# A change to a kernel

A Trainium2 kernel in Tile. Each change is traced through the code before it is run; then its result is given, and at the end why.

## The inputs

From the reference program:

~~~python
D_MODEL = 1024
BATCH = 1
SEQ = 256
DEPTH = 2
D_FF = 2816
CONV_K = 4
SSM_EXPAND = 2
SSM_INNER = SSM_EXPAND * D_MODEL
SSM_HEAD_DIM = 64
SSM_HEADS = SSM_INNER // SSM_HEAD_DIM
SSM_GROUPS = 4
SSM_STATE = 128
SSM_CONV_DIM = SSM_INNER + 2 * SSM_GROUPS * SSM_STATE
SSM_CHUNK = 128
DN_HEADS = 8
DN_HEAD_K = 128
DN_HEAD_V = 128
DN_K_DIM = DN_HEADS * DN_HEAD_K
DN_V_DIM = DN_HEADS * DN_HEAD_V
DN_CONV_DIM = 2 * DN_K_DIM + DN_V_DIM
DN_CHUNK = 64
IN_SPLIT_SIZES = (SSM_INNER, SSM_CONV_DIM, SSM_HEADS,
                  DN_CONV_DIM, DN_V_DIM, DN_HEADS, DN_HEADS,
                  D_MODEL, D_MODEL)
IN_DIM = sum(IN_SPLIT_SIZES)
EPS = 1e-6
kernel_name = "hybrid_ssd_gdn_macaron_trunk"
_drawn_inputs = setup_inputs
def setup_inputs(seed: int = 0) -> dict:
    key = jax.random.key(seed)
    k = jax.random.split(key, 23)
    f32 = jnp.float32
    def dense(kk, shape, fan_in):
        return jax.random.normal(kk, shape, f32) * fan_in ** -0.5
    def gain(kk, shape):
        return 1.0 + 0.02 * jax.random.normal(kk, shape, f32)
    def dt_bias(kk, shape):
        u = jax.random.uniform(kk, shape, f32)
        dt = jnp.exp(u * (math.log(0.1) - math.log(1e-3)) + math.log(1e-3))
        return dt + jnp.log(-jnp.expm1(-dt))
    def a_log(kk, shape):
        return jnp.log(jax.random.uniform(kk, shape, f32, 1.0, 16.0))
    L = DEPTH
    return {
        "x": jax.random.normal(k[0], (BATCH, SEQ, D_MODEL), f32),
        "ffn1_norm": gain(k[1], (L, D_MODEL)),
        "ffn1_w_in": dense(k[2], (L, D_MODEL, 2 * D_FF), D_MODEL),
        "ffn1_w_out": dense(k[3], (L, D_FF, D_MODEL), D_FF),
        "mix_norm": gain(k[4], (L, D_MODEL)),
        "w_in": dense(k[5], (L, D_MODEL, IN_DIM), D_MODEL),
        "ssm_conv_w": dense(k[6], (L, CONV_K, SSM_CONV_DIM), CONV_K),
        "ssm_conv_b": 0.02 * jax.random.normal(k[7], (L, SSM_CONV_DIM), f32),
        "ssm_dt_bias": dt_bias(k[8], (L, SSM_HEADS)),
        "ssm_a_log": a_log(k[9], (L, SSM_HEADS)),
        "ssm_d": 1.0 + 0.1 * jax.random.normal(k[10], (L, SSM_HEADS), f32),
        "ssm_norm": gain(k[11], (L, SSM_INNER)),
        "ssm_w_branch": dense(k[12], (L, SSM_INNER, D_MODEL), SSM_INNER),
        "dn_conv_w": dense(k[13], (L, CONV_K, DN_CONV_DIM), CONV_K),
        "dn_dt_bias": dt_bias(k[14], (L, DN_HEADS)),
        "dn_a_log": a_log(k[15], (L, DN_HEADS)),
        "dn_norm": gain(k[16], (L, DN_HEAD_V)),
        "dn_w_branch": dense(k[17], (L, DN_V_DIM, D_MODEL), DN_V_DIM),
        "w_out": dense(k[18], (L, D_MODEL, D_MODEL), D_MODEL),
        "ffn2_norm": gain(k[19], (L, D_MODEL)),
        "ffn2_w_in": dense(k[20], (L, D_MODEL, 2 * D_FF), D_MODEL),
        "ffn2_w_out": dense(k[21], (L, D_FF, D_MODEL), D_FF),
        "final_norm": gain(k[22], (D_MODEL,)),
    }
def setup_inputs(seed=0):
    import zlib
    import numpy as np
    out = dict(_drawn_inputs(seed))
    spreads = {}
    factors = {'ffn1_norm': 3.879,
     'ssm_conv_b': 2.948,
     'ssm_norm': 17.561,
     'dn_norm': 29.208,
     'ffn2_norm': 5.748,
     'final_norm': 7.957}
    for name, (base, spread) in spreads.items():
        noise = np.random.default_rng([zlib.crc32(name.encode()), seed]).standard_normal(out[name].shape)
        drawn = base * np.exp(spread * noise) if base else spread * noise
        out[name] = __import__('jax').numpy.asarray(drawn.astype(out[name].dtype))
    for name, factor in factors.items():
        out[name] = (out[name] * factor).astype(out[name].dtype)
    return out
~~~

## The kernel

This version passes the check below. Parts that the changes do not touch are left out, as marked.

~~~python
from contextlib import ExitStack, nullcontext
import concourse.bass as bass
import concourse.tile as tile
from concourse import mybir
from concourse._compat import with_exitstack
F32 = mybir.dt.float32
F32R = mybir.dt.float32r
I32 = mybir.dt.int32
AF = mybir.ActivationFunctionType
ALU = mybir.AluOpType
AX = mybir.AxisListType
PSUM = bass.MemoryType.PSUM
DRAM = bass.MemoryType.DRAM
P = 128
D = 1024
S = 256
DEPTH = 2
FF = 2816
EPS = 1e-6
KT = D // P
FC = FF // 256
GS = 4
LPW = 48 * 5 + 16 + 1
RPW = 112
CW = 7 * P
PRI = 400
NRAW = 5
NSPL = 5
PAIRS = tuple(range(FF // 256 - 1))
REST = tuple(p for p in range(FF // 256) if p not in PAIRS)
N_SUMS = 3 * len(PAIRS)
N_LATE = 3
EARLY = {4: 0, 8: 2, 12: 3, 16: 4}
AFTER = [1 + e * (2 * FC - 3) // (N_SUMS - N_LATE) for e in range(N_SUMS - N_LATE)] + [2 * (FC - 1)] * N_LATE
ORDER = """
z20 s z10 z11 s z21 s M k1 k0 q1 k2 k3 K10 q3 q0 K32 I v0 q2 I Q30 z30 v1 z31 v2 v3 V01 d0 d2 V23
I I d1 I I Q12 R b3/R b2/R b0/R R b1 R x00 R d3/R x01/R R P R R g10 g11 D0 E0 S0 x10 T0 D1 E1
x11 g12 o g13 S1 x20 T1 x21 N D2 E2 y S2 D3 E3 x30 x31 T2 g00 g01 g02 S3 g03 T3
""".split()
@with_exitstack
def trunk_kernel(ctx, tc, x, wst, wsm, norms, lpar, rpar, cst, out):
    nc = tc.nc
    V, A, G, PE = nc.vector, nc.scalar, nc.gpsimd, nc.tensor
    cpool = ctx.enter_context(tc.tile_pool(name="cpool", bufs=1))
    wpool = ctx.enter_context(tc.tile_pool(name="wpool", bufs=1))
    slots = ctx.enter_context(tc.tile_pool(name="slots", bufs=1))
    padp = ctx.enter_context(tc.tile_pool(name="padp", bufs=1))
    s2 = ctx.enter_context(tc.tile_pool(name="s2", bufs=9))
    sm = ctx.enter_context(tc.tile_pool(name="sm", bufs=1))
    padp.tile([P, 8], F32, name="pad")
    accp = ctx.enter_context(tc.tile_pool(name="accp", bufs=4, space=PSUM))
    trp = ctx.enter_context(tc.tile_pool(name="trp", bufs=2, space=PSUM))
    dram = ctx.enter_context(tc.tile_pool(name="dram", bufs=2, space=DRAM))
    def act(o, i, func=AF.Copy, **kw):
        return A.activation(out=o, in_=i, func=func, **kw)
    def tt(o, a, b, op):
        return V.tensor_tensor(out=o, in0=a, in1=b, op=op)
    def stt(o, a, s, b, op0, op1):
        return V.scalar_tensor_tensor(out=o, in0=a, scalar=s, in1=b, op0=op0, op1=op1)
    def ts(o, a, s1, op0, sc2=None, op1=None):
        if op1 is None:
            return V.tensor_scalar(out=o, in0=a, scalar1=s1, scalar2=None, op0=op0)
        return V.tensor_scalar(out=o, in0=a, scalar1=s1, scalar2=sc2, op0=op0, op1=op1)
    def f(ap):
        return ap.bitcast(F32)
    def tmp2(name):
        return s2.tile([P, 512], F32, tag="s2", name=name)
    turn = [0]
    def trb(name, side=None):
        if side is None:
            side = turn[0] % 2
            turn[0] += 1
        return trp.tile([P, 512], F32, tag=("tr", "tq")[side], name=name)
    def accb(name):
        return accp.tile([P, 512], F32, tag="acc", name=name)
    def small(shape, name, bufs=2):
        return sm.tile(shape, F32, tag=name, name=name, bufs=bufs)
    n_ffn = 2 + 2 * (FC - 1) + FC
    n_mix = (wst.shape[0] - 2 * DEPTH * n_ffn) // DEPTH
    def lower(w0, n):
        return (f"lower{n}", [w0 + q for q in PAIRS[2 * n : 2 * n + 2]])
    def ffn_stream(u0, first=()):
        out = [(kind, 2 * u0 + i) for i, kind in enumerate(first + ("half",) * (4 - len(first)))]
        j, w0 = 2 * u0 + 4, u0 + n_ffn - FC
        for i in range(2 * (FC - 1) + 1):
            if i < 2 * (FC - 1):
                out += [("half", j + 2 * i), ("half", j + 2 * i + 1)]
            out += [(f"sums{e % 3}", w0 + PAIRS[e // 3]) for e in range(N_SUMS) if AFTER[e] == i]
            if i in EARLY:
                out.append(lower(w0, EARLY[i]))
        for p in REST:
            out += [("half", 2 * (w0 + p)), ("half", 2 * (w0 + p) + 1)]
        out += [lower(w0, n) for n in range(len(PAIRS) // 2) if n not in EARLY.values()]
        return out
    stream, unit = [], 0
    for _ in range(DEPTH):
        stream += ffn_stream(unit)
        unit += n_ffn
        stream += [("half", j) for j in range(2 * unit, 2 * (unit + n_mix))]
        unit += n_mix
        stream += ffn_stream(unit, ("first0", "first1"))
        unit += n_ffn
    state = {"loaded": 0, "prepped": 0, "taken": 0, "last": None, "late": None, "hold": False, "bind": None, "middle": None, "pairs": 0}
    raws, halves, sums = {}, {}, {}
    def load(j):
        kind, u = stream[j]
        if kind in ("sums1", "sums2"):
            return
        if kind == "sums0":
            r = slots.tile([P, 4, 512], F32, tag=("sA", "sL")[state["pairs"] % 2], name="wpair")
            state["pairs"] += 1
            state["last"] = nc.sync.dma_start(r[:].rearrange("p b c -> p (b c)"), wst[u])
        else:
            r = wpool.tile([P, 1024], F32, tag="wraw", name="wraw", bufs=NRAW)
            if kind == "half" or kind.startswith("first"):
                state["last"] = nc.sync.dma_start(r[:], wst[u // 2, :, (u % 2) * 1024 : (u % 2 + 1) * 1024])
            else:
                for i, v in enumerate(u):
                    state["last"] = nc.sync.dma_start(r[:, i * 512 : (i + 1) * 512], wst[v, :, 1024:1536])
        raws[j] = r
    def prep(j):
        kind = stream[j][0]
        if kind in ("lower3", "lower4"):
            tags = ("y2", "y3") if kind == "lower3" else ("sI", "sG")
            hi, lo = (slots.tile([P, 1024], F32R, tag=t_, name="wlow") for t_ in tags)
        elif kind.startswith("first"):
            both = slots.tile([P, 2, 1024], F32R, tag=("sC", "sD")[int(kind[-1])], name="wfirst")
            hi, lo = both[:, 0], both[:, 1]
        elif kind.startswith("lower"):
            both = slots.tile([P, 2, 1024], F32R, tag=("sJ", "sB", "sH")[int(kind[-1])], name="wlow")
            hi, lo = both[:, 0], both[:, 1]
        else:
            hi = wpool.tile([P, 1024], F32R, tag="whi", name="whi", bufs=NSPL)
            lo = wpool.tile([P, 1024], F32R, tag="wlo", name="wlo", bufs=NSPL)
        halves[j] = (hi, lo)
        if not kind.startswith("sums"):
            r = raws.pop(j)
            state["hi"] = act(hi[:], r[:])
            tt(lo[:], r[:], f(hi[:]), ALU.subtract)
            return
        h2, l2 = (w[:].rearrange("p (b c) -> p b c", b=2) for w in (hi, lo))
        if kind == "sums0":
            sums["r"] = r = raws.pop(j)
            src = r[:, 0::3]
        else:
            src = sums["s"][:, 0 if kind == "sums1" else 1]
        act(h2, src)
        tt(l2, src, f(h2), ALU.subtract)
        r, sm_ = sums["r"], sums["s"]
        if kind == "sums0":
            tt(sm_[:, 0], r[:, 1:2].to_broadcast([P, 2, 512]), src, ALU.subtract)
        elif kind == "sums1":
            tt(sm_[:, 1, 0], sm_[:, 0, 0], r[:, 3], ALU.subtract)
            tt(sm_[:, 1, 1], r[:, 2], sm_[:, 1, 0], ALU.add)
    def ahead(key, n, fn):
        while state[key] < min(n, len(stream)):
            with ExitStack() as order:
                if fn is prep:
                    for ins in state["bind"] or ():
                        order.enter_context(tc.issue_after(ins.ins))
                fn(state[key])
            state[key] += 1
    def take():
        j = state["taken"]
        state["taken"] = j + 1
        ahead("loaded", j + NSPL + NRAW - 1, load)
        ahead("prepped", j + 1 if state["hold"] else j + NSPL, prep)
        return halves.pop(j)
    def rsqrt(o, v, shape):
        state["pow"] = G.tensor_tensor(out=o, in0=v, in1=mhalf[:, 0:1].to_broadcast(shape), op=ALU.pow)
    def norm_vec(i):
        nw = cpool.tile([P, D], F32, tag="nw", name="nw")
        with tc.issue_after(state["last"].ins):
            nc.sync.dma_start(nw[:], norms[i].partition_broadcast(P))
        return [nw[:, n * 512 : (n + 1) * 512] for n in range(2)]
    h = cpool.tile([P, 2, D], F32, name="h")
    cs = cpool.tile([P, CW], F32, name="cs")
    row = slots.tile([1, D], F32, tag="y0", name="row")
# ... lines 179 to 182 left out
    nc.sync.dma_start(cs[:, 0:P], cst[:, 0:P])
    ahead("loaded", 1, load)
    nc.sync.dma_start(h[:, 1, :], x[P : 2 * P, :])
    ahead("loaded", 4, load)
    ident = cs[:, 0:P]
    U = cs[:, P : 2 * P]
    UU = cs[:, P : 3 * P]
    LIMN = cs[:, 3 * P : 3 * P + 64]
    LIMT = cs[:, 3 * P + 64 : 4 * P]
    SEL = [cs[:, 4 * P : 5 * P], cs[:, 5 * P : 6 * P]]
    LAST = cs[:, 6 * P : 7 * P]
    mhalf = cpool.tile([P, 1], F32, name="mhalf")
# ... lines 195 to 197 left out
    one = slots.tile([1, P], F32, tag="y1", name="one")
    V.memset(one[:], 1.0)
    def idle(n, behind=None):
        ps = trb("idle", 1)
        with tc.issue_after(behind.ins) if behind else nullcontext():
            PE.matmul(ps[:, :n], zero[:, 0:P], zero[:, :n], start=True, stop=True)
    idle(256)
    nw0 = [accb("nw0")[:] for _ in range(2)]
    for n in range(2):
        ins = PE.matmul(nw0[n], one[:], row[:, n * 512 : (n + 1) * 512], start=True, stop=True)
    idle(512, ins)
    uTh = cpool.tile([P, KT, S], F32R, name="uTh")
    uTl = cpool.tile([P, KT, S], F32R, name="uTl")
    def rstd_of(t):
        ss = small([P, 2], "ss")
        for n in (1, 0) if t else (0, 1):
            junk = tmp2("junk")
            state["sq"] = act(
                junk[:], h[:, t, n * 512 : (n + 1) * 512], AF.Square, scale=1.0 / 32.0, accum_out=ss[:, n : n + 1]
            )
        z = small([P, 2], "zz")
        state["zz"] = ts(z[:, 0:1], ss[:, 0:1], ss[:, 1:2], ALU.add, EPS, ALU.add)
        rsqrt(z[:, 1:2], z[:, 0:1], [P, 1])
        return z[:, 1:2]
    def rms_chain(t, nw):
        r = rstd_of(t)
        hns = []
        for n in range(2):
            hn = tmp2("hn")
            ins = stt(hn[:], h[:, t, n * 512 : (n + 1) * 512], r, nw[n], ALU.mult, ALU.mult)
            hns.append(hn)
        return ins, hns
    def turn_in(t, hns, behind=None):
        for n in range(2):
            bank = trb("hnT", t)
            with tc.issue_after(behind.ins) if behind else nullcontext():
                for k in range(4):
                    ins = PE.transpose(bank[:, k * P : (k + 1) * P], hns[n][:, k * P : (k + 1) * P], ident)
            state["turned"] = ins
            oh = uTh[:, 4 * n : 4 * n + 4, t * P : (t + 1) * P]
            ol = uTl[:, 4 * n : 4 * n + 4, t * P : (t + 1) * P]
            bv = bank[:].rearrange("p (k t) -> p k t", k=4)
            done = [act(oh, bv), tt(ol, bv, f(oh), ALU.subtract)]
        return done
    def norm_in(nw, add, lead=2):
        for t in range(2):
            with tc.high_priority(offset=PRI):
                added = add(t)
                ins, hns = rms_chain(t, nw)
                if t == 1:
                    state["late"] = hns
                else:
                    square = state["sq"]
                    done = turn_in(t, hns, state["behind"])
            if t == 0:
                state["hold"], state["bind"] = False, (square, ins)
                ahead("prepped", state["taken"] + lead, prep)
                state["bind"] = done
            elif lead == 2:
                state["bind"] = added
                ahead("prepped", state["taken"] + 3, prep)
                state["bind"] = [state["zz"]]
    def first_norm(nw):
        with tc.high_priority(offset=PRI):
            done = turn_in(0, rms_chain(0, nw)[1])
            idle(512, state["turned"])
        with tc.issue_after(done[0].ins), tc.issue_after(done[1].ins):
            ahead("prepped", 1, prep)
        with tc.high_priority(offset=PRI), tc.issue_after(state["hi"].ins):
            ins, state["late"] = rms_chain(1, nw)
        with tc.issue_after(ins.ins):
            ahead("prepped", 2, prep)
    def mm3(ps, lh, ll, rh, rl, start, stop, shared=False):
        PE.matmul(ps, lh, rh, start=start, stop=False, skip_group_check=shared)
        PE.matmul(ps, lh, rl, start=False, stop=False, skip_group_check=shared)
        return PE.matmul(ps, ll, rh, start=False, stop=stop, skip_group_check=shared)
    def mm3w(ps, wh, wl, mh, ml, start, stop, shared=False):
        PE.matmul(ps, wh, mh, start=start, stop=False, skip_group_check=shared)
        PE.matmul(ps, wh, ml, start=False, stop=False, skip_group_check=shared)
        return PE.matmul(ps, wl, mh, start=False, stop=stop, skip_group_check=shared)
    def tok_half(ps, t, k0, w):
        wh, wl = w
        for kt in (k0, k0 + 1):
            cs_ = slice((kt - k0) * 512, (kt - k0 + 1) * 512)
            ts_ = slice(t * P, (t + 1) * P)
            ins = mm3(ps[t][:], uTh[:, kt, ts_], uTl[:, kt, ts_], wh[:, cs_], wl[:, cs_], kt == 0, kt == KT - 1)
        return ins
    def first_chunk(ps):
        state["hold"] = True
        ws = [take() for _ in range(3)]
        ins = tok_half(ps, 0, 0, ws[0])
        with tc.high_priority(offset=PRI):
            done = turn_in(1, state["late"], ins)
        state["late"] = None
        with tc.issue_after(done[0].ins):
            ws.append(take())
        state["hold"] = False
        ins = tok_half(ps, 0, 2, ws[1])
        with tc.issue_after(ins.ins):
            for t, q in ((0, 2), (1, 0), (1, 1), (1, 2), (0, 3), (1, 3)):
                tok_half(ps, t, 2 * q, ws[q])
    def tok_chunk(ps, ks):
        ws = [(k, take()) for k in ks[::2]]
        for t, (k0, w) in [(t, w) for t in range(2) for w in ws]:
            ins = tok_half(ps, t, k0, w)
            if state["late"] and k0 == 4:
                with tc.high_priority(offset=PRI):
                    turn_in(1, state.pop("late"), ins)
                state["late"] = None
        state["unit"] = ins
    def behind_unit():
        return tc.issue_after(state["unit"].ins)
    def chan_chunk(ps, between=None):
        ws = [take(), take()]
        for a in range(2):
# ... lines 313 to 317 left out
            for q in range(2):
                wh, wl = ws[q]
                for k in range(4):
# ... lines 321 to 327 left out
                        uTl[:, kt, :],
                        kt == 0,
                        kt == KT - 1,
                    )
        state["unit"] = ins
    def out_chunks(ps, stat, ks, last, group=1, split=False, fresh=True):
        for g0 in range(0, len(ks), group):
            kk = ks[g0 : g0 + group]
            ws = [(k, take()) for k in kk]
            if state["hold"]:
                ahead("prepped", state["taken"] + 2, prep)
            for t in range(2):
                order = [(k, n) for n in range(2) for k in range(len(kk))]
                if t == 1 and not split:
                    order = [(k, n) for k in range(len(kk)) for n in range(2)]
                for i, (k, n) in enumerate(order):
                    k, (wh, wl) = ws[k]
                    sh, sl = stat(k, t)
                    ins = mm3(
                        ps[t][n][:], sh, sl,
                        wh[:, n * 512 : (n + 1) * 512], wl[:, n * 512 : (n + 1) * 512],
                        k == 0 and fresh, k == last, not fresh,
                    )
                    if t == 1 and i == 5:
                        state["behind"] = ins
    def adder(po):
        def add(t):
            added = []
            for n in (1, 0) if t else (0, 1):
                hv = h[:, t, n * 512 : (n + 1) * 512]
                added.append(stt(hv, po[t][n][:], 0.5, hv, ALU.mult, ALU.add))
            return added
        return add
    def close(po, stat, n_k, nw):
        out_chunks(po, stat, list(range(2)), n_k - 1, group=2)
        out_chunks(po, stat, list(range(2, n_k - NSPL)), n_k - 1)
        state["hold"] = True
        out_chunks(po, stat, list(range(n_k - NSPL, n_k)), n_k - 1, group=NSPL)
        norm_in(nw, adder(po))
    def ffn(nxt):
        n_p, n_r = len(PAIRS), len(REST)
        sums["s"] = slots.tile([P, 2, 2, 512], F32, tag="sB", name="sums")
        kept = [slots.tile([P, 2 * n_r + n_p // 2, S], F32R, tag=t_, name="gh") for t_ in ("sE", "sF")]
# ... lines 371 to 373 left out
        def split(k, bv):
            act(gh[:, k : k + 2], bv)
            tt(gl[:, k : k + 2], bv, f(gh[:, k : k + 2]), ALU.subtract)
        blk = {}
        def blocks(p):
            blk[p] = slots.tile([P, 7, P], F32, tag=("y0", "y1")[PAIRS.index(p) % 2], name="blk")
            return blk[p][:, 0:2], blk[p][:, 4::2]
        def block_sums(p):
            x, i = blk.pop(p), PAIRS.index(p)
            tt(x[:, 2], x[:, 0], x[:, 4], ALU.add)
            tt(x[:, 0:4:3], x[:, 0:2], x[:, 1:3], ALU.subtract)
            tt(x[:, 5], x[:, 6], x[:, 3], ALU.add)
            ab[i] = slots.tile([P, 2, 7, P], F32R, tag=("sC", "sD")[i % 2], name="ab")
            hi, lo = ab[i][:, 0], ab[i][:, 1]
            act(hi, x[:])
            tt(lo, x[:], f(hi), ALU.subtract)
            for a_, v in zip(a12, (hi, lo)):
                act(a_[:, i], f(v[:, 6]))
        ps = [accb("f0"), accb("f1")]
        if state["taken"] == 0:
            first_chunk(ps)
        else:
            tok_chunk(ps, range(KT))
        gt = []
        with tc.high_priority(offset=PRI):
            for t in range(2):
                sg = tmp2("sg")
# ... lines 401 to 403 left out
        def first_pair(behind):
            bank = trb("gT", 1)
            with tc.high_priority(offset=PRI):
                with tc.issue_after(behind.ins):
                    for k in range(2):
                        for t in range(2):
                            PE.transpose(
                                bank[:, k * S + t * P : k * S + (t + 1) * P], gt[t][:, k * P : (k + 1) * P], ident
                            )
                for k, d in enumerate(blocks(0)):
                    act(d, bank[:, k * S : (k + 1) * S].rearrange("p (t i) -> p t i", t=2))
                block_sums(0)
        po, extra, low = [], [], {}
# ... lines 417 to 430 left out
        for c in range(FC - 1):
# ... lines 432 to 436 left out
            for a in range(2):
                pc = trb("fc", 0)
                chan_chunk(pc, first_pair if c == a == 0 else None)
                sg = s2.tile([P, S], F32, tag="ca", name="sg", bufs=2)
# ... lines 441 to 458 left out
        for e in range(N_SUMS - N_LATE, N_SUMS):
            product(take(), e // 3, e % 3)
        def hv(t, n):
            return h[:, t, n * 512 : (n + 1) * 512]
        b7, b6 = extra
# ... lines 464 to 472 left out
        def stat(k, t):
            return gh[:, k, t * P : (t + 1) * P], gl[:, k, t * P : (t + 1) * P]
# ... lines 475 to 506 left out
    def mixer(l, nxt):
        with tc.issue_after(state["last"].ins):
            lp = cpool.tile([P, LPW], F32, tag="lp", name="lp")
            nc.sync.dma_start(lp[:], lpar[l])
            rp = cpool.tile([P, RPW], F32, tag="rp", name="rp")
            nc.sync.dma_start(rp[:], rpar[l].partition_broadcast(P))
            wsr = s2.tile([P, KT, 48], F32, tag="s2", name="wsr")
            nc.sync.dma_start(wsr[:], wsm[l])
        wsc = cpool.tile([P, KT, 2, 48], F32R, tag="wsc", name="wsc")
# ... lines 516 to 523 left out
        def tok_unit(key, part, done):
            if part != 1:
                open_[key] = [accb("t0"), accb("t1")]
            tok_chunk(open_[key], range(KT) if part is None else range(4 * part, 4 * part + 4))
            if part != 0:
                for t in range(2):
                    done(t, open_[key][t])
        def z_unit(g, part):
            if part != 1:
                yz[g] = slots.tile([P, 2, 512], F32, tag=f"y{g}", name="yz")
            tok_unit(("z", g), part, lambda t, ps: act(yz[g][:, t, :], ps[:], AF.Silu))
        def conv(ps, ti, dest, bias):
            cp = lp[:, 5 * ti : 5 * ti + 5]
            ca = s2.tile([P, S], F32, tag="ca", name="ca", bufs=2)
            if bias:
                act(ca[:], ps, AF.Identity, scale=cp[:, 3:4], bias=cp[:, 4:5])
            else:
                act(ca[:], ps, AF.Copy, scale=cp[:, 3:4])
            for j in range(1, 4):
                stt(ca[:, j:], ps[:, : S - j], cp[:, 3 - j : 4 - j], ca[:, j:], ALU.mult, ALU.add)
            act(dest, ca[:].rearrange("p (c i) -> p c i", c=4), AF.Silu)
# ... lines 545 to 550 left out
        rows = sm.tile([40, 2, P], F32, tag="rows", name="rows", bufs=1)
        rdram = dram.tile([40, S], F32, tag="rdram", name="rdram")
        gbt = []
        def scalars():
# ... lines 555 to 559 left out
            smT = s2.tile([96, S], F32, tag="s2", name="smT")
# ... lines 561 to 565 left out
            ps_ = s2.tile([P, 2, 48], F32, tag="s2", name="ps_")
# ... lines 567 to 569 left out
            scr = s2.tile([P, 5, 2, 40], F32, tag="s2", name="scr")
# ... lines 571 to 613 left out
        kP = slots.tile([P, 4, 4, 2, 64], F32, tag="sA", name="kP")
        qP = slots.tile([P, 4, 4, 2, 64], F32, tag="sB", name="qP")
        Q = slots.tile([P, 16, P], F32, tag="sC", name="Q")
        AT = slots.tile([P, 16, P], F32, tag="sD", name="AT")
        T = slots.tile([P, 16, P], F32, tag="sE", name="T")
        TT = slots.tile([P, 16, P], F32, tag="sF", name="TT")
# ... lines 620 to 622 left out
        dT = slots.tile([P, 16, 64], F32, tag="sI", name="dT")
        dN = slots.tile([P, 16, 64], F32, tag="y3", name="dN")
        kd = slots.tile([P, 3, 4, P], F32, tag="sG", name="kd")
        vb = slots.tile([P, 4, 4, P], F32, tag="sH", name="vb")
# ... lines 627 to 634 left out
        def masks():
            for hp in range(4):
                gb = s2.tile([P, 2, 4, 64], F32, tag="s2", name="gb")
# ... lines 638 to 664 left out
        def turned(src, hp):
            bank = trb("turned")
            for c in range(4):
                PE.transpose(bank[:, c * P : (c + 1) * P], src[:, hp, c].rearrange("p a i -> p (a i)"), ident)
            nb = small([P, 4], "nb")
            junk = tmp2("x2")
            for c in range(4):
                sl = slice(c * P, (c + 1) * P)
                act(junk[:, sl], bank[:, sl], AF.Square, accum_out=nb[:, c : c + 1])
            return bank, nb
        def own(bank, x, y, hp):
            for c in range(4):
                for a in range(2):
                    PE.matmul(
                        bank[64 * a : 64 * a + 64, c * 64 : (c + 1) * 64], x[:, hp, c, a, :], y[:, hp, c, a, :],
                        start=True, stop=True,
                    )
        qev = {}
        def k_unit(hp):
# ... lines 684 to 687 left out
            def rest():
# ... lines 689 to 697 left out
                kk = s2.tile([P, 4, 64], F32, tag="s2", name="kk")
# ... lines 699 to 714 left out
            def rest():
                _, nb = turned(qP, hp)
                yield
                ts(oe[:, hp], nb[:], EPS, ALU.add, EPS * 128.0, ALU.mult)
                qkb = trb("qkb")
                own(qkb, kP, qP, hp)
                for a in range(2):
                    rows_ = slice(64 * a, 64 * a + 64)
                    qk = qkb[rows_, 0:256].rearrange("p (c i) -> p c i", c=4)
                    tt(AT[rows_, 4 * hp : 4 * hp + 4, rows_], dT[rows_, 4 * hp : 4 * hp + 4], qk, ALU.mult)
                yield
            return rest()
        def v_unit(hp):
            ps = accb("vv")
            chan_chunk(ps)
            vP = s2.tile([P, 4, 2, 64], F32, tag="s2", name="vP")
            for a in range(2):
                conv(ps[:, a * S : (a + 1) * S], 16 + 2 * hp + a, vP[:, :, a, :], False)
            def rest():
                vtb = trb("vtb")
                for c in range(4):
                    PE.transpose(vtb[:, c * P : (c + 1) * P], vP[:, c].rearrange("p a i -> p (a i)"), ident)
                yield
                for c in range(4):
                    act(vb[:, c, hp, :], vtb[:, c * P : (c + 1) * P], scale=c2[:, hp, c : c + 1])
                yield
            return rest()
        def invert():
            dq1 = dram.tile([P, 16, 16], F32, tag="dq1", name="dq1")
            dq2 = dram.tile([P, 2, 16, 16], F32, tag="dq2", name="dq2")
# ... lines 745 to 747 left out
            X = s2.tile([P, 16, 16], F32, tag="s2", name="X")
            X2 = s2.tile([P, 2, 16, 16], F32, tag="s2", name="X2")
# ... lines 750 to 763 left out
            for b in range(8):
                r0 = 16 * b
                nc.sync.dma_start(T[r0 : r0 + 16, :, r0 : r0 + 16], dq2[r0 : r0 + 16, 0].rearrange("pr r s -> r pr s"))
                nc.sync.dma_start(TT[r0 : r0 + 16, :, r0 : r0 + 16], dq2[r0 : r0 + 16, 1].rearrange("pr r s -> r pr s"))
            yield
            def half_mm(bank, i, lhsT, rhs, w=64):
                for r in (0, 64):
                    PE.matmul(bank[r : r + 64, i * w : (i + 1) * w], lhsT[:, r : r + 64], rhs, start=True, stop=True)
            def first(name, o):
                outs = []
                for half in range(2):
                    yb = trb(name)
                    for i in range(8):
                        pr = 8 * half + i
                        half_mm(
                            yb, i, Q[:, pr, :],
                            TT[:, pr, :].rearrange("p (b o s) -> p b o s", b=64 // o, o=2)[:, :, 1, :],
                        )
                    y = tmp2("Y")
                    act(y[:], yb[:])
                    outs.append(y)
                return outs
            def second(name, ys, half):
                wb = trb(name)
                for i in range(8):
                    half_mm(wb, i, T[:, 8 * half + i, :], ys[half][:, i * 64 : (i + 1) * 64])
                return wb
            ys = first("yb", 16)
            yield
            for half in range(2):
                p0 = 8 * half
                wb = second("wb", ys, half)
                for b in range(4):
                    r0 = 32 * b
                    act(
                        TT[r0 : r0 + 16, p0 : p0 + 8, r0 + 16 : r0 + 32],
                        wb[r0 : r0 + 16].rearrange("p (x b s) -> p x b s", x=8, b=4)[:, :, b, :],
                        scale=-1.0,
                    )
                    V.transpose(T[r0 : r0 + 32, p0 : p0 + 8, r0 : r0 + 32], TT[r0 : r0 + 32, p0 : p0 + 8, r0 : r0 + 32])
            yield
            ys = first("yb2", 32)
            yield
            for half in range(2):
                p0 = 8 * half
                wb = second("wb2", ys, half)
                for b in range(2):
                    r0 = 64 * b
                    act(
                        TT[r0 : r0 + 32, p0 : p0 + 8, r0 + 32 : r0 + 64],
                        wb[r0 : r0 + 32].rearrange("p (x b s) -> p x b s", x=8, b=2)[:, :, b, :],
                        scale=-1.0,
                    )
            yield
        so4 = small([P, 4, 4], "so4", 1)
        def recur():
            St = slots.tile([P, 2, 4, P], F32, tag="sI", name="St")
            for c in range(4):
                if c > 0:
# ... lines 823 to 833 left out
                    for hp in range(4):
                        state["rec"] = stt(
                            rh[:, hp * P : (hp + 1) * P], ksb[:, hp * P : (hp + 1) * P], c3n[:, hp, c : c + 1],
                            vb[:, c, hp, :], ALU.mult, ALU.add,
                        )
                    for hp in range(4):
                        act(os_[:, hp * P : (hp + 1) * P], qsb[:, hp * P : (hp + 1) * P], scale=eG[:, hp, c : c + 1])
                    rv = rh[:]
                    yield
                else:
                    rv = vb[:, 0].rearrange("p h d -> p (h d)")
                vnb = trb("vnb")
                for hp in range(4):
                    PE.matmul(vnb[:, hp * P : (hp + 1) * P], TT[:, 4 * hp + c, :], rv[:, hp * P : (hp + 1) * P], start=True, stop=True)
                vn = tmp2("vn")
                act(vn[:], vnb[:])
                yield
                if c < 3:
                    sbk = [trb("sb0"), trb("sb1")]
                    for hp in range(4):
                        for a in range(2):
                            PE.matmul(
                                sbk[a][:, hp * P : (hp + 1) * P],
                                kd[64 * a : 64 * a + 64, c, hp, :], vn[64 * a : 64 * a + 64, hp * P : (hp + 1) * P],
                                start=True, stop=True,
                            )
                    for a in range(2):
                        if c == 0:
                            act(St[:, a].rearrange("p h d -> p (h d)"), sbk[a][:])
                        else:
                            for hp in range(4):
                                sv = sbk[a][:, hp * P : (hp + 1) * P]
                                stt(St[:, a, hp, :], St[:, a, hp, :], egl[:, 2 * hp + a, c : c + 1], sv, ALU.mult, ALU.add)
                ob = trb("ob")
                for hp in range(4):
                    PE.matmul(ob[:, hp * P : (hp + 1) * P], AT[:, 4 * hp + c, :], vn[:, hp * P : (hp + 1) * P], start=True, stop=True)
                ov = vb[:, c].rearrange("p h d -> p (h d)")
                if c > 0:
# ... lines 872 to 877 left out
                V.tensor_reduce(out=so[:], in_=o2[:].rearrange("p (h d) -> p h d", h=4), axis=AX.X, op=ALU.add)
                stt(so[:], so[:], 1.0 / 128.0, oe[:, :, c], ALU.mult, ALU.add)
                rsqrt(so4[:, c], so[:], [P, 4])
                yield
                tt(vb[:, c], vb[:, c], so4[:, c, :, None].to_broadcast([P, 4, P]), ALU.mult)
        def drain(g):
            for _ in g:
                pass
        def zd_unit(hp):
            ps = accb("zd")
            chan_chunk(ps)
            act(late["zdT"][:, 2 * hp : 2 * hp + 2, :].rearrange("p h t -> p (h t)"), ps[:], AF.Silu)
        def bc_unit(i, dst):
            ps = accb("bc")
            chan_chunk(ps)
            for a in range(2):
                conv(ps[:, a * S : (a + 1) * S], 24 + 2 * i + a, dst[:, 2 * i + a].rearrange("p (c i) -> p c i", c=4), True)
        late = {}
        def bcm(i):
            if "BC" not in late:
                late["BC"] = slots.tile([P, 8, S], F32, tag="sC", name="BC")
            bc_unit(i, late["BC"])
        def zdm(i):
            if "zdT" not in late:
                late["zdT"] = slots.tile([P, 8, S], F32, tag="sJ", name="zdT")
            zd_unit(i)
        def ssd_pre():
            BT, CT = late["BC"][:, 0:4], late["BC"][:, 4:8]
            cbt = slots.tile([P, 3 * GS, P], F32, tag="sF", name="cbt")
            late["cb10"] = cb10 = cbt[:, 2 * GS :]
            late["cbm"] = cbm = cbt[:, : 2 * GS].rearrange("p (g t) l -> p g t l", g=GS)
            for gg in range(2):
                cb0 = trb("cb0")
# ... lines 911 to 913 left out
                act(cb10[:, 2 * gg : 2 * gg + 2], cv[:, :, 1])
                tt(cbm[:, 2 * gg : 2 * gg + 2, 0], cv[:, :, 0], U[:, None, :].to_broadcast([P, 2, P]), ALU.mult)
            cb1 = trb("cb1")
            for g in range(GS):
                PE.matmul(cb1[:, g * P : (g + 1) * P], BT[:, g, P : 2 * P], CT[:, g, P : 2 * P], start=True, stop=True)
            tt(cbm[:, :, 1], cb1[:].rearrange("p (g l) -> p g l", g=GS), U[:, None, :].to_broadcast([P, GS, P]), ALU.mult)
            yield
        xsT = {}
        decs = {}
        def decay(g):
            dc = slots.tile([P, 8, 2, P], F32, tag=("sL", "sA", "sB")[g % 3], name="dc")
            nc.sync.dma_start(
                dc[:].rearrange("p h t l -> p (h t l)"),
                rdram[8 * g : 8 * g + 8].rearrange("a b -> (a b)").partition_broadcast(P),
            )
            with tc.issue_after(state["rec"].ins):
                tt(
                    dc[:], dc[:],
                    ac[:, :, 8 * g : 8 * g + 8].rearrange("p t h -> p h t")[:, :, :, None].to_broadcast([P, 8, 2, P]),
                    ALU.subtract,
                )
            dv = dc[:].rearrange("p h t l -> p (h t l)")
            ts(dv, dv, 0.0, ALU.min)
            act(dv, dv, AF.Exp)
            decs[g] = dc
        def masked(g):
            dc = decs[g]
            tt(dc[:], dc[:], late["cbm"][:, g, None].to_broadcast([P, 8, 2, P]), ALU.mult)
        def xs_unit(g, i):
            if i == 0:
                xsT[g] = slots.tile([P, 4, S], F32, tag=("sK", "sG")[g % 2], name="xsT")
            ps = accb("xs")
            chan_chunk(ps)
            for a in range(2):
                conv(
                    ps[:, a * S : (a + 1) * S], 32 + 4 * g + 2 * i + a,
                    xsT[g][:, 2 * i + a].rearrange("p (c i) -> p c i", c=4), True,
                )
        def ssd(g):
            dc = decs[g]
            hs = slice(8 * g, 8 * g + 8)
            def bc8(ap):
                return ap[:, :, None].to_broadcast([P, 8, 64])
            def v8(ap):
                return ap.rearrange("p (h d) -> p h d", h=8)
            xd, xt = [], []
            for t in range(2):
                xb_ = trb("xsb")
                with behind_unit():
                    for k in range(4):
                        PE.transpose(xb_[:, k * P : (k + 1) * P], xsT[g][:, k, t * P : (t + 1) * P], ident)
                d1 = tmp2("xD")
                d2 = tmp2("xdt")
                tt(v8(d1[:]), v8(xb_[:]), bc8(dsk[:, hs]), ALU.mult)
                tt(v8(d2[:]), v8(xb_[:]), bc8(sp[:, t, hs]), ALU.mult)
                xd.append(d1)
                xt.append(d2)
            xe = tmp2("xe")
            tt(v8(xe[:]), v8(xt[0][:]), bc8(dE[:, hs]), ALU.mult)
            yield
            for t in range(2):
                yb = trb("ydb")
                with behind_unit():
                    for hh in range(8):
                        for r in (0, 64):
# ... lines 979 to 983 left out
            yob = trb("yob")
            PE.matmul(yob[:], late["cb10"][:, g, :], xe[:], start=True, stop=True)
            yo = tmp2("yo")
            tt(v8(yo[:]), v8(yob[:]), bc8(eA[:, hs]), ALU.mult)
            tt(xd[1][:], xd[1][:], yo[:], ALU.add)
            ss = small([P, 2], "sss")
            for t in range(2):
                yv = yz[g][:, t, :]
                state["rec"] = tt(yv, yv, xd[t][:], ALU.mult)
                jk = tmp2("jk")
                act(jk[:], yv, AF.Square, accum_out=ss[:, t : t + 1])
            ts(ss[:], ss[:], 1.0 / 512.0, ALU.mult, EPS, ALU.add)
            rr = small([P, 2], "srr")
            rsqrt(rr[:], ss[:], [P, 2])
            for t in range(2):
                yv = yz[g][:, t, :]
# ... lines 1000 to 1002 left out
        def gate(s_, u):
            if s_ not in tg:
                tg[s_] = slots.tile([P, KT, S], F32, tag=("sD", "sE")[s_], name="tg")
            ps = accb("g")
            chan_chunk(ps)
            act(tg[s_][:, 2 * u : 2 * u + 2, :].rearrange("p k t -> p (k t)"), ps[:], AF.Tanh, scale=0.5)
        brT = {}
        def dn_T(hp):
            bank = trb("oT")
            bv = bank[:].rearrange("p (a c i) -> p a c i", a=2, c=4)
            for c in range(4):
                PE.transpose(bv[:, :, c, :], vb[:, c, hp, :], ident)
            og = tmp2("og")
            stt(og[:], bank[:], dnw, late["zdT"][:, 2 * hp : 2 * hp + 2, :].rearrange("p h t -> p (h t)"), ALU.mult, ALU.mult)
            oh = s2.tile([P, 2, S], F32R, tag="s2", name="bh")
            ol = s2.tile([P, 2, S], F32R, tag="s2", name="bl")
            act(oh[:].rearrange("p a t -> p (a t)"), og[:])
            tt(ol[:].rearrange("p a t -> p (a t)"), og[:], f(oh[:]).rearrange("p a t -> p (a t)"), ALU.subtract)
            brT[("d", hp)] = (oh, ol)
        def ss_T(j):
            bank = trb("yT")
            g, k0 = j // 2, (j % 2) * 2
            for k in range(2):
                for t in range(2):
                    c0 = (k0 + k) * P
                    PE.transpose(bank[:, k * S + t * P : k * S + (t + 1) * P], yz[g][:, t, c0 : c0 + P], ident)
            oh = s2.tile([P, 2, S], F32R, tag="s2", name="bh")
            ol = s2.tile([P, 2, S], F32R, tag="s2", name="bl")
            for k in range(2):
                w = snw[:, 2 * j + k : 2 * j + k + 1]
                act(oh[:, k], bank[:, k * S : (k + 1) * S], scale=w)
                stt(ol[:, k], bank[:, k * S : (k + 1) * S], w, f(oh[:, k]), ALU.mult, ALU.subtract)
            brT[("s", j)] = (oh, ol)
        def branch(kind, n, mk):
            ps = [accb("b") for _ in range(4)]
            mk_at = 1
            for j in range(n):
                while mk_at < min(j + 2, n):
                    mk(mk_at)
                    mk_at += 1
                oh, ol = brT.pop((kind, j))
                ws = [take(), take()]
                for b in range(4):
                    for k, (wh, wl) in enumerate(ws):
                        for a in range(2):
                            c0 = (2 * b + a) * P
                            state["unit"] = mm3w(
                                ps[b][:, a * S : (a + 1) * S], wh[:, c0 : c0 + P], wl[:, c0 : c0 + P],
                                oh[:, k], ol[:, k], j == 0 and k == 0 and a == 0, j == n - 1 and k == 1, True,
                            )
            return ps
        def pair(v, b):
            return v[:, 2 * b : 2 * b + 2, :].rearrange("p k t -> p (k t)")
        def dn_branch():
            ps = branch("d", 4, dn_T)
            for b in range(4):
                v = pair(tg[1], b)
                stt(v, v, 1.0, ps[b][:], ALU.add, ALU.mult)
# ... lines 1061 to 1116 left out
        mh = slots.tile([P, KT, S], F32R, tag="sJ", name="mh")
        ml = slots.tile([P, KT, S], F32R, tag="sH", name="ml")
# ... lines 1119 to 1125 left out
        po = [[accb("o"), accb("o")] for _ in range(2)]
        def stat(k, t):
            return mh[:, k, t * P : (t + 1) * P], ml[:, k, t * P : (t + 1) * P]
        close(po, stat, 8, nxt)
    first_norm(nw0)
    def rest_of_constants():
        with tc.issue_after(state["last"].ins):
            nc.sync.dma_start(cs[:, P:CW], cst[:, P:CW])
        return norm_vec(1)
# ... lines 1135 to 1139 left out
    po, end = ends
    for t in range(2):
        ss = small([P, 2], "ss")
        o = [tmp2("fo") for _ in range(2)]
        def add(n, bank, b=0, w=512):
            c0 = n * 512 + b
            return stt(h[:, t, c0 : c0 + w], bank[:, b : b + w], 0.5, h[:, t, c0 : c0 + w], ALU.mult, ALU.add)
        def square(n, acc, b=0, w=512):
            junk = tmp2("junk")
            act(junk[:, :w], h[:, t, n * 512 + b : n * 512 + b + w], AF.Square, scale=1.0 / 32.0, accum_out=acc)
        def weigh(n, b=0, w=512):
            c0 = n * 512 + b
            return tt(o[n][:, b : b + w], h[:, t, c0 : c0 + w], nw[n][:, b : b + w], ALU.mult)
# ... lines 1153 to 1180 left out
def _layout(inp):
    import numpy as np
    f32 = np.float32
    def cols(w):
        n = w.shape[1] // 512
        a = w.reshape(2, 4, P, n, 512)
        return a.transpose(3, 0, 2, 1, 4).reshape(2 * n, P, 2048)
    def chans(w):
        n = w.shape[1] // 256
        return w.reshape(8, P, n, 256).transpose(2, 1, 0, 3).reshape(n, P, 2048)
    def rows(w):
        n = w.shape[0] // 256
        return w.reshape(n, 2, P, 1024).transpose(0, 2, 1, 3).reshape(n, P, 2048)
    wst, wsm, lpar, rpar, norms = [], [], [], [], []
    for l in range(DEPTH):
        def ffn(wi, wo):
            gate, up = wi[:, :FF], wi[:, FF:]
            wst.append(cols(np.concatenate([gate[:, :256], up[:, :256]], axis=1)))
            both = np.stack([gate[:, 256:].reshape(D, -1, P), up[:, 256:].reshape(D, -1, P)], axis=2)
            wst.append(chans(both.reshape(D, -1)))
            wst.append(rows(wo))
# ... lines 1202 to 1223 left out
        wsm.append(np.concatenate([dt_s, a_d, b_d], axis=1).reshape(KT, P, 48).transpose(1, 0, 2))
        cw = np.zeros((48, P, 5), f32)
        dc = inp["dn_conv_w"][l]
# ... lines 1227 to 1251 left out
    U = (i[:, None] <= i[None, :]).astype(f32)
# ... lines 1253 to 1269 left out
def kernel(**inputs):
# ... lines 1271 to 1276 left out
    for name in ("x", "wst", "wsm", "norms", "lpar", "rpar", "cst"):
        a = np.ascontiguousarray(laid[name])
        arrays[f"in_{name}_dram"] = a
        args.append(nc.dram_tensor(f"in_{name}_dram", a.shape, mybir.dt.from_np(a.dtype), kind="ExternalInput").ap())
    args.append(nc.dram_tensor("out_dram", (S, D), F32, kind="ExternalOutput").ap())
# ... lines 1282 to 1286 left out
~~~

## The check

Each version is built for the chip and then run in the instruction-level simulator with its race detector on. The run must end, and the outputs must be finite and agree with the reference within bounds. A version can fail by a data race, a semaphore race, a deadlock, NaN or inf, wrong values, a read of memory that it has not written, or a refusal by the build. The simulator fills memory that was never written with NaN and refuses most reads of bytes that still belong to an earlier tile. Tile gives a tile its slot at its first write; tiles of one tag take their slots in the order in which the code first writes them, while other ready work may be reordered; a deadlock over slots is found when the kernel is built. The race detector takes semaphore waits and drains, with what follows from them, as order. Queue order serves between TensorE's matmuls and transposes, except in the row-tile case below; on another engine it does not order a compute instruction's write after an earlier compute instruction's read, whatever the distance. It also counts as data races, when nothing orders them, two engines on one PSUM bank and 32-partition quadrant, reads included; two matmuls from different row tiles of one tiling mode into one bank and quadrant; and two Pool instructions in which different Q7 cores both read or both write the same 16 partitions, the cores being counted from each operand's start partition. A wait on an engine's compute instruction covers its earlier compute instructions. Most reads of SBUF or PSUM bytes last written under another tensor's name are refused, padding included.

## Change 1, to the kernel above

~~~diff
--- before.py
+++ after.py
@@ -34,8 +34,8 @@
 AFTER = [1 + e * (2 * FC - 3) // (N_SUMS - N_LATE) for e in range(N_SUMS - N_LATE)] + [2 * (FC - 1)] * N_LATE
 ORDER = """
 z20 s z10 z11 s z21 s M k1 k0 q1 k2 k3 K10 q3 q0 K32 I v0 q2 I Q30 z30 v1 z31 v2 v3 V01 d0 d2 V23
-I I d1 I I Q12 R b3/R b2/R b0/R R b1 R x00 R d3/R x01/R R P R R g10 g11 D0 E0 S0 x10 T0 D1 E1
-x11 g12 o g13 S1 x20 T1 x21 N D2 E2 y S2 D3 E3 x30 x31 T2 g00 g01 g02 S3 g03 T3
+I I d1 I I Q12 R D0 b3/R b2/R b0/R R b1 R x00 R d3/R x01/R R P R D1 R E0 g10 g11 S0 x10 T0
+x11 E1 g12 o g13 S1 x20 T1 x21 N D2 E2 y S2 D3 E3 x30 x31 T2 g00 g01 g02 S3 g03 T3
 """.split()
 @with_exitstack
 def trunk_kernel(ctx, tc, x, wst, wsm, norms, lpar, rpar, cst, out):
@@ -800,7 +800,7 @@
                         wb[r0 : r0 + 16].rearrange("p (x b s) -> p x b s", x=8, b=4)[:, :, b, :],
                         scale=-1.0,
                     )
-                    V.transpose(T[r0 : r0 + 32, p0 : p0 + 8, r0 : r0 + 32], TT[r0 : r0 + 32, p0 : p0 + 8, r0 : r0 + 32])
+                    state["rec"] = V.transpose(T[r0 : r0 + 32, p0 : p0 + 8, r0 : r0 + 32], TT[r0 : r0 + 32, p0 : p0 + 8, r0 : r0 + 32])
             yield
             ys = first("yb2", 32)
             yield
@@ -846,7 +846,7 @@
                 for hp in range(4):
                     PE.matmul(vnb[:, hp * P : (hp + 1) * P], TT[:, 4 * hp + c, :], rv[:, hp * P : (hp + 1) * P], start=True, stop=True)
                 vn = tmp2("vn")
-                act(vn[:], vnb[:])
+                state["vn"] = act(vn[:], vnb[:])
                 yield
                 if c < 3:
                     sbk = [trb("sb0"), trb("sb1")]
@@ -933,12 +933,12 @@
                     ALU.subtract,
                 )
             dv = dc[:].rearrange("p h t l -> p (h t l)")
-            ts(dv, dv, 0.0, ALU.min)
-            act(dv, dv, AF.Exp)
+            with tc.issue_after(state["vn"].ins):
+                act(dv, dv, AF.Exp)
             decs[g] = dc
         def masked(g):
             dc = decs[g]
-            tt(dc[:], dc[:], late["cbm"][:, g, None].to_broadcast([P, 8, 2, P]), ALU.mult)
+            stt(dc[:], dc[:], 1.0, late["cbm"][:, g, None].to_broadcast([P, 8, 2, P]), ALU.min, ALU.mult)
         def xs_unit(g, i):
             if i == 0:
                 xsT[g] = slots.tile([P, 4, S], F32, tag=("sK", "sG")[g % 2], name="xsT")
~~~

### Trace

1. The diff by hunks.
   - `ORDER`: `D0` moves from after `g10 g11` to after the first `R`. `D1` and `E0` move up to around the last `R`, and `E1` moves to after `x11`. Tags concerned: `sL` (g=0) and `sA` (g=1), with `cbt` in `sF`.
   - `invert`: `state["rec"]` now also names a `V.transpose`.
   - `recur`: `state["vn"]` names the ScalarE copy out of `vnb`.
   - `decay`: `ts(dv, dv, 0.0, ALU.min)` is removed, and Exp goes behind `state["vn"]`.
   - `masked`: `tt(..., mult)` becomes `stt(dc, dc, 1.0, cbm, min, mult)`.

2. Are the new state keys set before use? `decay(0)` reads `state["rec"]`, now set in `invert`'s level-16 step. Every `I` stands before `Q12 R`, and four of them follow the first. The step that sets the key comes before two later yields of that generator, so it is traced before the first `R` uses the inverse. `state["vn"]` is assigned before the first printed yield of c=0, where `rv = vb[:, 0]...` takes the branch without a yield. One `R` therefore suffices for `D0`. Both keys exist.

3. Does `D1` take `sA` while `kP` is still to be read? `recur` has printed yields as follows: c=0 gives two (after `vn`, after `rsqrt`), and each of c=1, 2, 3 gives three. That makes 11 yields and 12 resumptions. The old order has R, b3/R, b2/R, b0/R, R, R, R, d3/R, x01/R, R, R, R, which is 12. In the new order `D1` follows the eleventh. The state products with the keys and queries belong to the start of c=3, ahead of its `rh` yield, which is resumption 9. The exact operands are in left-out lines 823 to 833, but they stand ahead of that yield. `D1`'s DMA into `sA` therefore has only earlier readers to wait for, on the printed count.

4. Does `D0` meet a live tile in `sL`? The printed users are `sums0` raws, taken by `("sA", "sL")[state["pairs"] % 2]`, and `dc` for g=0 and g=3. The first FFN's pair tiles are consumed by `prep` for `sums0` and `sums1` before the mixer. The next FFN's `load` of its first pair comes far later in the stream. `D3` still comes after `S0`. Lines 620 to 622 and 627 to 634 are left out, and no verdict rests on them.

5. Are `D0`'s sources written by then? `rdram` and `ac` belong to `scalars`, driven by the `s` entries at the head of `ORDER`. The DMA reads `rdram[8g : 8g+8]` and Tile tracks that dependency. `D0` reads nothing from `late`. `E0` reads `late["cbm"]`, made by `P`, and the new order keeps `P R D1 R E0`. `E1` still precedes `S1`. These reads all have writers under their own names.

6. Can the `issue_after` edges close a cycle? The subtract on VectorE follows an earlier VectorE transpose (g=0) or an earlier `rec` stt or tt. The Exp on ScalarE follows an earlier ScalarE `vn` copy. All edges point back in code order, and neither source waits for `dc`. For g=2 and g=3 `vn` is the last one of `recur`, long issued. No cycle appears.

7. Is the new `stt` legal? `in0` and the output are `dc` in SBUF, with the same shape [128, 8, 2, 128]. `in1` is the same broadcast of `cbm` in SBUF that the earlier `tt` took. The scalar is an immediate 1.0, with `min` then `mult` as ops. Both tensors span 128 partitions from partition 0, so their start quadrants agree, which the Trainium skill's VectorE page asks of two SBUF inputs. The in-place element order is unchanged.

8. Is the algebra the same? The old form gives exp(min(d,0))·m and the new gives min(exp(d),1)·m. These are equal for every finite d in exact arithmetic, provided exp(d) is kept as a number or +inf. For +inf, min gives 1, and a masked 0 in `cbm` gives 0. The numeric result after `masked` is therefore right. What remains is the value stored between the two.

9. How large does d become before Exp? `dc` holds rdram row value minus `ac`, where partition s is the source token and l the column in one 128-token block. The mask `U = (i[:, None] <= i[None, :])` keeps s ≤ l. For s > l the cumulative decay at l minus that at s is positive. At s=127, l=0 it is the sum of 127 steps of dt·a. `a_log` draws a from 1 to 16. `dt_bias` draws dt log-uniform from 0.001 to 0.1. The projection adds roughly unit-normal noise, which raises the mean softplus to about 1.6 times for small dt. With a=12 and dt=0.06 the sum is about 127·12·0.095 ≈ 145. With a=2 and dt=0.005 it is about 2.

10. Does fp32 Exp hold that? The limit is near 88.7, so a head needs mean dt·a above 0.70, or drawn dt·a above about 0.42. For a at 16 that means dt above 0.026, nearly 0.3 of the log range; averaged over a, about 0.15 of heads qualify. With 32 heads and two layers, about ten heads exceed the limit. The cumulative-sum code in `scalars` is left out, but the removed clamp at 0 and the mask fix its sign and reach. The ScalarE page says exp overflows far positive, so `act(dv, dv, AF.Exp)` stores +inf in `dc` for such heads.

11. Does any line remove the inf before it is stored? No. The clamp stood before Exp and is gone; the new `min` runs in `masked`, a separate later instruction that reads the stored inf. For `g=0` the inf sits in `sL` from `D0` to `E0`, across most of `recur`. Step 8 shows the output itself could still be finite, so the failure depends on non-finite intermediates being counted, which the check lists as "NaN or inf".

12. Weighing. Slots, keys, order edges and operands close in steps 2 to 7. The overflow in Exp is present on every schedule with these inputs, and it is the first fault met. The forecast is an infinite value on the way, at the Exp of `decay`. The remaining doubt is that the later `min` hides it from the outputs.

Verdict before the run: it produces NaN or inf (chance of passing: 36 in 100).

### Result

The version produced NaN or inf.

~~~text
NonfiniteError: dt.float32@dc_4937_set:[[2048, 128], [1, 2048]]_acted has 195 nonfinite elements, 0.0743865966796875%
~~~

## Trying a fix

Steps 10 and 11 found this fault. The message's dc_4937, 128 by 2048, is `dc` as ScalarE's `act(dv, dv, AF.Exp)` wrote it, with 195 nonfinite elements. The clamp must stand before Exp; the later `min` in `masked` acts only after the overflow is stored.

~~~diff
--- before.py
+++ after.py
@@ -934,4 +934,5 @@
                 )
             dv = dc[:].rearrange("p h t l -> p (h t l)")
+            ts(dv, dv, 0.0, ALU.min)
             with tc.issue_after(state["vn"].ins):
                 act(dv, dv, AF.Exp)
~~~

With `ts(dv, dv, 0.0, ALU.min)` back, Exp sees nothing above 0 and returns about 1 at most, so no group can overflow. The `min` with 1.0 in `masked` then changes nothing of note. No slot or tile is added, and the moved entries and both issue edges stay. The remaining risk is a fault of the new order, or of a left-out line behind it, that the stop at Exp hid. Chance of passing: 88 in 100.

The patched version passed the check.

The run confirms that the clamp before Exp removes the stored infinity, and that no later fault stopped the check; the patched version was not run on a chip. The patch cures the fault. It gives up one part of the change, the dropped VectorE pass, and leaves `ALU.min` with 1.0 in `masked` as a second clamp with almost nothing left to do. The moved `ORDER` entries and the `vn` edge passed together with it, none tested alone.

## Why change 1 failed

The rule that decides the case comes from the check, which lists "NaN or inf" as a failure, and from its message, which counts them in a tile on the way and not in an output. Before the change, `ts(dv, dv, 0.0, ALU.min)` kept every argument of Exp at most 0, the masked half included.

By the code's arithmetic a chip's output is likely unharmed: min(inf, 1.0) is 1 and only then meets the mask's 0, so no inf times 0 arises.

The trace in hindsight. Steps 9 to 11 decided it: unclamped positive differences, Exp overflow, and a `min` that comes an instruction too late.

Step 2 miscounts twice. "four of them follow the first": `ORDER` has six `I`, so five follow. "before two later yields": three printed yields follow that loop. Neither changes the finding that both keys exist.

Step 10's "about ten heads" is an estimate that rests on the left-out `scalars`, and the message, which covers one `dc` tile, does not test it. Step 11's placing of the inf in `sL` for `g=0` is not tested either, since the message names no group. Step 3 leans on left-out lines 823 to 833; the patched version keeps the early `D1` and passed. The result settles step 12's doubt: a later `min` does not excuse the stored infinity.

To carry over. When a clamp is moved from the argument of Exp to its result, bound the argument over every element computed, masked ones included, because this check rejects the infinity as it is stored even if a later min and mask would remove it.
